# A change to a kernel

A Trainium2 kernel in Tile. Each change is traced through the code before it is run; then its result is given, and at the end why.

## The inputs

From the reference program:

~~~python
D_MODEL = 2048
BATCH = 1
SEQ = 256
DEPTH = 1
HEAD_DIM = 128
ATTN_Q_HEADS = 16
ATTN_KV_HEADS = 4
ATTN_GROUP = ATTN_Q_HEADS // ATTN_KV_HEADS
IDX_HEADS = 16
IDX_DIM = 64
TOPK_MAX = 256
Q_BLOCK = 128
RET_HEADS = 8
RET_QK_DIM = 128
RET_V_DIM = 256
RET_CHUNK = 128
ROPE_BASE = 10000.0
D_FF = 4 * D_MODEL
EPS = 1e-6
ATTN_W = ATTN_Q_HEADS * HEAD_DIM
KV_W = ATTN_KV_HEADS * HEAD_DIM
IDX_Q_W = IDX_HEADS * IDX_DIM
RET_QK_W = RET_HEADS * RET_QK_DIM
RET_V_W = RET_HEADS * RET_V_DIM
IN_SPLITS = (ATTN_W, KV_W, KV_W, IDX_Q_W, IDX_DIM, IDX_HEADS,
             RET_QK_W, RET_QK_W, RET_V_W, RET_V_W, D_MODEL, D_MODEL)
D_IN = ATTN_W + 2 * KV_W + IDX_Q_W + IDX_DIM + IDX_HEADS + 2 * RET_QK_W + 2 * RET_V_W + 2 * D_MODEL
kernel_name = "hybrid_dsa_retention_gated_block"
_drawn_inputs = setup_inputs
def setup_inputs(seed: int = 0) -> dict:
    key = jax.random.key(seed)
    ks = jax.random.split(key, 14)
    def w(k, shape, fan_in):
        return jax.random.normal(k, shape, jnp.float32) * fan_in ** -0.5
    def gain(k, shape):
        return 1.0 + 0.02 * jax.random.normal(k, shape, jnp.float32)
    return {
        "x": jax.random.normal(ks[0], (BATCH, SEQ, D_MODEL), jnp.float32),
        "ln1_g": gain(ks[1], (DEPTH, D_MODEL)),
        "w_in": w(ks[2], (DEPTH, D_MODEL, D_IN), D_MODEL),
        "q_norm_g": gain(ks[3], (DEPTH, HEAD_DIM)),
        "k_norm_g": gain(ks[4], (DEPTH, HEAD_DIM)),
        "ret_gn_g": gain(ks[5], (DEPTH, RET_V_W)),
        "ret_gn_b": 0.02 * jax.random.normal(ks[6], (DEPTH, RET_V_W), jnp.float32),
        "w_up_attn": w(ks[7], (DEPTH, ATTN_W, D_MODEL), ATTN_W),
        "w_up_ret": w(ks[8], (DEPTH, RET_V_W, D_MODEL), RET_V_W),
        "w_out": w(ks[9], (DEPTH, D_MODEL, D_MODEL), D_MODEL),
        "ln2_g": gain(ks[10], (DEPTH, D_MODEL)),
        "w_ff1": w(ks[11], (DEPTH, D_MODEL, D_FF), D_MODEL),
        "w_ff2": w(ks[12], (DEPTH, D_FF, D_MODEL), D_FF),
    }
def setup_inputs(seed=0):
    import zlib
    import numpy as np
    out = dict(_drawn_inputs(seed))
    spreads = {}
    factors = {'ln1_g': 2.672,
     'q_norm_g': 8.0,
     'k_norm_g': 8.0,
     'ret_gn_g': 8.0,
     'ret_gn_b': 8.0,
     'ln2_g': 9.87}
    for name, (base, spread) in spreads.items():
        noise = np.random.default_rng([zlib.crc32(name.encode()), seed]).standard_normal(out[name].shape)
        drawn = base * np.exp(spread * noise) if base else spread * noise
        out[name] = __import__('jax').numpy.asarray(drawn.astype(out[name].dtype))
    for name, factor in factors.items():
        out[name] = (out[name] * factor).astype(out[name].dtype)
    return out
~~~

## The kernel

This version passes the check below. Parts that the changes do not touch are left out, as marked.

~~~python
import math
from contextlib import ExitStack
import numpy as np
import concourse.bass as bass
import concourse.tile as tile
from concourse import mybir
from concourse._compat import with_exitstack
F32 = mybir.dt.float32
F32R = mybir.dt.float32r
I32 = mybir.dt.int32
AF = mybir.ActivationFunctionType
ALU = mybir.AluOpType
AX = mybir.AxisListType
P = 128
D = 2048
S = 256
T = S // P
DK = D // P
BN = 512
HD = 128
NKV = 4
GRP = 4
IH = 16
ID = 64
RH = 8
RD = 128
RV = 256
DFF = 4 * D
KC, HC = 4, 2
FG = 8
NG = DFF // (FG * P)
TOPK = min(256, S // 4)
EPS = 1e-6
BIG = 1e30
GONE = -3e38
OFF_AQ, OFF_AK, OFF_AV, OFF_IQ = 0, 2048, 2560, 3072
OFF_RQ, OFF_RK, OFF_RV, OFF_RG, OFF_GA, OFF_GB = 4176, 5200, 6224, 8272, 10320, 12368
IN = 368
IW = 3 * IN
C_ID = 0
C_CM = 128
C_DEC = 256
C_END = 2304
def constants():
    f = np.float32
    c = np.zeros((P, C_END), f)
    c[:, C_ID:C_ID + P] = np.eye(P, dtype=f)
    i = np.arange(P)
    c[:, C_CM:C_CM + P] = np.where(i[None, :] <= i[:, None], f(-BIG), f(-2 * BIG))
    lg = np.log(1.0 - np.exp2(-5.0 - np.arange(RH))).astype(f)
    diff = (i[None, :] - i[:, None]).astype(f)
    for h in range(RH):
        own, far = (np.exp((lg[h] * d).astype(np.float64)).astype(f) for d in (np.maximum(diff, 0), diff + f(P)))
        d = C_DEC + 2 * h * P
        c[:, d:d + P], c[:, d + P:d + 2 * P] = np.where(diff >= 0, own, f(0)), far
    inv = (10000.0 ** (-np.arange(0, RD, 2, dtype=np.float64) / RD)).astype(f)
    ang = (np.arange(S, dtype=f)[:, None] * inv[None, :]).astype(f).astype(np.float64)
    cos, sin = np.cos(ang).astype(f), np.sin(ang).astype(f)
    tab = np.zeros((P, 2, T, 2, RD), f)
    for k, sc in enumerate((f(1), f(RD ** -0.5))):
        for t in range(T):
            cs, sn = cos[t * P:(t + 1) * P] * sc, sin[t * P:(t + 1) * P] * sc
            tab[:, k, t, 0] = np.concatenate([cs, cs], 1)
            tab[:, k, t, 1] = np.concatenate([-sn, sn], 1)
    return c, tab.reshape(P, -1)
def stream():
    b = []
    def cols(key, off, n):
        b.extend(((key, i), "w_in", 0, DK, off + i * BN, BN) for i in range(n))
# ... lines 70 to 92 left out
HK = DK // 2
QUARTERS = {"A": (0, 0), "B": (0, 1), "C": (HK, 1), "D": (HK, 0)}
X11, X12, X22, G5, G6, G3, G7, X21 = 0, 1, 2, 3, 4, 5, 6, 6
PRODUCTS = ((X11, "A"), (G5, "A"), (G7, "B"), (G3, "C"), (G6, "C"), (X12, "D"), (X22, "D"))
ORDER = (0, 1, 3, 2, 4, 5, 6)
SUMS = {3: ("A", "B", 0), 6: ("A", "B", 1), 9: ("B", "C", 0), 12: ("B", "C", 1),
        15: ("C", "A", 0), 18: ("C", "A", 1), 22: ("D", "C", 0), 25: ("D", "C", 1)}
F2_HALVES = (1, 0)
def merged(g):
    f = iter([("F2", g - 1, i, h, s) for i in range(D // BN) for h in F2_HALVES for s in range(KC // HC)])
    out = []
    for n, p in enumerate(ORDER):
        for h in range(HK // KC):
            out += [("Q", g, n, h, s) for s in range(KC // HC)]
            if g > 1 or (n, h) > (0, 0):
                out.append(next(f))
        if p == 4:
            out.append(next(f))
    return out + list(f)
PAIR = (("UR", 0), ("UR", 1))
PARTS = ((0, 1, 2), (3,))
BESIDE = {"GA": "UA", "GB": "RG"}
def beside(key, u):
    f = iter([((BESIDE[key], 2 * u + i), h, s) for i in (1, 0) for h in range(DK // KC) for s in range(KC // HC)])
    begin = (key, u) == ("GA", 0)
    out = [next(f) for _ in range(4 if begin else 0)]
    for n, p in enumerate(ORDER):
        for h in range(HK // KC):
            out += [("Q", (key, u), n, h, s) for s in range(KC // HC)]
            if not begin or 2 * n + h not in (0, 10, 13):
                out.append(next(f))
        if p == 4:
            out.append(next(f))
    return out + list(f)
@with_exitstack
def block_kernel(ctx, tc, cst, rot, xt, gains, w, x, ret_gn_g, ret_gn_b, out):
    nc = tc.nc
    x, out = x[0], out[0]
    cp = ctx.enter_context(tc.tile_pool(name="cp", bufs=1))
    wp = ctx.enter_context(tc.tile_pool(name="wp", bufs=1))
    rp = ctx.enter_context(tc.tile_pool(name="rp", bufs=1, side="right"))
    sp = ctx.enter_context(tc.tile_pool(name="sp", bufs=1, side="right"))
    px = ctx.enter_context(tc.tile_pool(name="px", bufs=1, side="right"))
    ap = [ctx.enter_context(tc.tile_pool(name="a0", bufs=1)), tc.alloc_tile_pool(name="a1", bufs=1, reuse_waits="tile")]
    ep = tc.alloc_tile_pool(name="ep", bufs=1, side="right", reuse_waits="tile")
    dp = ctx.enter_context(tc.tile_pool(name="dp", bufs=1, space=bass.MemoryType.DRAM))
    PS = {}
    def banks(**n):
        for pool in reversed(list(PS.values())):
            pool.release()
        PS.clear()
        for name, bufs in n.items():
            PS[name] = tc.alloc_tile_pool(name=name + str(len(uid)), bufs=bufs, space=bass.MemoryType.PSUM, reuse_waits="tile")
        uid.append(0)
    uid = [0]
    ONE = dict(pm=4, pt=2, pa=2)
    TWO = dict(pf=4, pq=3, pt=1)
    THREE = dict(pt=1, pq=3, pf=4)
    banks(**ONE)
    W_NORM, W_SOFT, W_GN = 3, 5, 7
    n_stg, n_mid, n_sm = 8, {"ep": 12, "e4": 20}, 24
    late = {"ep": ep, "stg": ep}
    n_stage = [0]
    def nm(s):
        uid[0] += 1
        return f"{s}_{uid[0]}"
    def stage(shape=(P, BN)):
        n_stage[0] += 1
        pool, bufs = (late["stg"], 2) if n_stage[0] % 4 == 0 and "stg" in late else (sp, n_stg - 2)
        return pool.tile(list(shape), F32, tag="stg", name=nm("stg"), bufs=bufs)
    def mid(shape, dtype=F32):
        return late["ep"].tile(list(shape), dtype, tag="mid", name=nm("mid"), bufs=n_mid[late["ep"].name])
    def small(w):
        return sp.tile([P, w], F32, tag="small", name=nm("small"), bufs=n_sm)
    def psum_t():
        return PS["pt"].tile([P, BN], F32, tag="pt", name=nm("pt"))
    def psum_a():
        return PS["pa"].tile([P, BN], F32, tag="pa", name=nm("pa"))
    def act_pair(slot):
        a = ap[slot].tile([P, DK, 2, S], F32R, tag="act", name=nm("act"))
        return a[:, :, 0, :], a[:, :, 1, :], a
    work = []
    def step():
        for g in list(work):
            if next(g, work) is work:
                work.remove(g)
    def drain():
        while work:
            step()
    gT = cp.tile([P, 2 * DK + 2], F32, name="gT")
    nc.scalar.dma_start(gT, gains)
    g1, g2 = gT[:, 0:DK], gT[:, DK:2 * DK]
    gq, gk = gT[:, 2 * DK:2 * DK + 1], gT[:, 2 * DK + 1:2 * DK + 2]
    xts = px.tile([P, DK, S], F32, tag="big2", name="xts")
    nc.scalar.dma_start(xts[:, :1, :], xt[:, :1, :])
    xsb = [stage() for _ in range(T * 4)]
    csb = cp.tile([P, C_DEC], F32, name="csb")
    ident = csb[:, C_ID:C_ID + P]
    cmk = csb[:, C_CM:C_CM + P]
    warm = cp.tile([P, P], F32, name="warm")
    nc.vector.memset(warm, 0.0)
    wps = psum_a()
    for _ in range(11):
        nc.tensor.matmul(wps[:, :P], warm, warm, start=True, stop=True)
    wout = small(8)
    nc.scalar.activation(wout, warm[:, :8], AF.Copy)
    nc.vector.memset(warm, 1.0)
    at, B, use, off = {}, {}, [], 0
    for key, name, _, nk, _, n in stream():
        B[key] = (nk, n)
        for h in range(nk // KC):
            at[key, h] = (w[off:off + KC * P * n].rearrange("(p c n) -> p c n", p=P, c=KC), n)
            if name != "w_ff2" and key[0] not in QUARTERS and key[0] not in BESIDE.values() and key not in PAIR:
                use += [(z, h, s) for s in range(KC // HC) for z in {("AK", 0): (), ("I", 0): (("AK", 0), key)}.get(key, (key,))]
            off += KC * P * n
        if key == ("RG", 3):
            use += [z for gate in BESIDE for u in range(2) for z in beside(gate, u)]
# ... lines 210 to 214 left out
    def tile_of(item):
        if item[0] == "Q":
            return (PRODUCTS[ORDER[item[2]]][1], item[1], item[3]), 0
        if item[0] == "F2":
            return item[:4], 0
        return item[0], item[1]
    def sum_of(item):
        if item[0] == "Q":
            one = SUMS.get(4 * item[2] + 2 * item[3] + item[4])
            if one:
                return [((x, item[1], one[2]), 0) for x in one[:2]]
        return []
# ... lines 227 to 239 left out
    def ring(key):
        return key[0][0] in BESIDE.values() or (key[0][0] == "F2" and key[0][1] < NG - 1)
    LOAD_AHEAD, SPLIT_AHEAD = 8, 2
    HT = KC // HC
    XROWS = (3, 5, 6, 7)
    def load(i):
# ... lines 246 to 250 left out
        else:
            pool, tag, bufs = rp, "raw", 4
            if key[0][0] in QUARTERS:
                phase = type(key[0][1])
                quarter[phase] = quarter.get(phase, 0) + 1
                if (quarter[phase] - 1) % 6 >= 4:
                    pool, tag, bufs = late["f2"], "rawb", 2
            r = raws[key] = pool.tile([P, KC, BN], F32, tag=tag, name=nm("raw"), bufs=bufs)
        if i >= 2 * DK // KC:
            nc.sync.dma_start(r[:, :, :n], src)
        elif i % 2:
            (one, n0), k = at[loads[i - 1]], i // 2 * KC
            pieces = ((0, 1), (1, 1), (2, 2)) if i == 1 else ((0, 2), (2, 2))
            for c0, c in pieces:
                if k + c0:
# ... lines 266 to 273 left out
    def split(i):
        item = use[i]
        key, h = tile_of(item), item[-1]
        raw, n = raws[key], at[key][1]
        if sum_of(item):
            one, two = (raws[z] for z in sum_of(item))
            nc.vector.tensor_tensor(one, one, two, op=ALU.add)
        pool, bufs = wp, 3
        if i % 4 == 3 and "f1" in late and (late["f1_to"] is None or i < late["f1_to"]):
            pool, bufs = late["f1"], 1
            fourth.add(i)
        hi = pool.tile([P, HC, BN], F32R, tag="whi", name=nm("whi"), bufs=bufs)
        lo = pool.tile([P, HC, BN], F32R, tag="wlo", name=nm("wlo"), bufs=bufs)
        for c0, nk in ((0, 1), (1, 1)) if i < 4 else ((0, HC),):
            src = raw[:, h * HC + c0:h * HC + c0 + nk, :n]
            a, b = hi[:, c0:c0 + nk, :n], lo[:, c0:c0 + nk, :n]
            nc.scalar.activation(a, src, AF.Copy)
            nc.vector.tensor_tensor(b, src, a.bitcast(F32), op=ALU.subtract)
        parts[i] = (hi, lo)
    def room(i):
        return not ring(loads[i]) or second_w[0] - n_second[0] // HT < 2
    def depth(i):
        j = i + (3 - i) % 4
        return SPLIT_AHEAD + (j in fourth or (j == i + 3 and "f1" in late and (late["f1_to"] is None or j < late["f1_to"])))
    def ahead(i):
        for _ in range(2):
            while next_load[0] < len(loads) and first_use[next_load[0]] <= i + LOAD_AHEAD and room(next_load[0]):
                load(next_load[0])
                next_load[0] += 1
            while next_split[0] < min(len(use), i + depth(i) + 1):
                n_second[0] += ring(tile_of(use[next_split[0]]))
                split(next_split[0])
                next_split[0] += 1
    def weights(what):
        i = now[0]
        assert use[i] == what, (use[i], what)
        now[0] += 1
        ahead(i)
        return parts.pop(i)
    def run_block(key, act, before=None, ps=None, k0=0, k1=None):
        nk, n = B[key]
        ps = ps or [PS["pm"].tile([P, BN], F32, tag="pm", name=nm("pm")) for _ in range(T)]
        for k in range(k0, k1 or nk):
            if k % HC == 0:
                ws = weights((key, k // KC, k % KC // HC))
            if before:
                before(k)
            step()
            products(ps, [p[:, :n] for p in (ws[0][:, k % HC], ws[1][:, k % HC])], [act(k, t) for t in range(T)], k == 0, k == nk - 1)
        return [p[:, :n] for p in ps]
    def products(ps, ws, xs, first, last, skip=False):
        hi, lo = ws
        for p, (h, l) in zip(ps, xs):
            d = p[:, :hi.shape[-1]]
            nc.tensor.matmul(d, h, hi, start=first, stop=False, skip_group_check=skip)
            nc.tensor.matmul(d, h, lo, start=False, stop=False, skip_group_check=skip)
            nc.tensor.matmul(d, l, hi, start=False, stop=last, skip_group_check=skip)
    def of(a):
        return lambda k, t: tuple(z[:, k, t * P:(t + 1) * P] for z in a[:2])
    def rsqrt(v, n, mul):
        a, y, u = small(n), small(n), small(n)
        nc.vector.tensor_scalar(a, v, mul, EPS, op0=ALU.mult, op1=ALU.add)
        nc.vector.tensor_scalar(y.bitcast(I32), a.bitcast(I32), -0.5, float(0x5F3759DF), op0=ALU.mult, op1=ALU.add)
        for _ in range(3):
            nc.vector.tensor_tensor(u, y, y, op=ALU.mult)
            nc.vector.scalar_tensor_tensor(u, u, -0.5, a, op0=ALU.mult, op1=ALU.mult)
            nc.vector.scalar_tensor_tensor(y, u, 1.5, y, op0=ALU.add, op1=ALU.mult)
        return y
    def split_into(act, k0, nk, t, ps):
        src = ps.rearrange("p (c i) -> p c i", c=nk)
        hi = act[0][:, k0:k0 + nk, t * P:(t + 1) * P]
        lo = act[1][:, k0:k0 + nk, t * P:(t + 1) * P]
        nc.scalar.activation(hi, src, AF.Copy)
        nc.vector.tensor_tensor(lo, src, hi.bitcast(F32), op=ALU.subtract)
    def transpose_in(act, k0, t, src, wait=2):
        for _ in range(wait):
            yield
        ps = psum_t()
        for c in range(4):
            nc.tensor.transpose(ps[:, c * P:(c + 1) * P], src[:, c * P:(c + 1) * P], ident)
        split_into(act, k0, 4, t, ps)
    hT = act_pair(0)
    ss1 = small(T * 4)
    def prepare(k):
        for c in range(k + 2 if k else 0, min(k + 3, DK)):
            g, src = g1[:, c:c + 1], xts[:, c, :]
            nc.scalar.activation(hT[0][:, c, :], src, AF.Copy, scale=g)
            nc.vector.scalar_tensor_tensor(hT[1][:, c, :], src, g, hT[0][:, c, :].bitcast(F32),
                                           op0=ALU.mult, op1=ALU.subtract)
    def squares(k):
        if k == 6:
            nc.sync.dma_start(csb, cst[:, :C_DEC])
        for i in {8: (0, 1), 10: (2, 3), 11: (4, 5), 13: (6, 7)}.get(k, ()):
            nc.scalar.activation(xsb[i], xsb[i], AF.Square, accum_out=ss1[:, i:i + 1])
    psK, psI = ([PS["pm"].tile([P, BN], F32, tag="pm", name=nm("pm")) for _ in range(T)] for _ in range(2))
    for k in range(0, DK, HC):
        run_block(("AK", 0), of(hT), before=lambda c: (prepare(c), squares(c)), ps=psK, k0=k, k1=k + HC)
        psI = run_block(("I", 0), of(hT), ps=psI, k0=k, k1=k + HC)
    ss = small(T)
    nc.vector.tensor_reduce(ss, ss1.rearrange("p (t i) -> p t i", t=T), axis=AX.X, op=ALU.add)
    r1 = cp.tile([P, T], F32, name="r1")
    nc.vector.tensor_copy(r1, rsqrt(ss, T, 1.0 / D))
    rows = [r1[:, t:t + 1] for t in range(T)]
    rho = cp.tile([P, 1], F32, name="rho")
    nc.vector.reciprocal(rho, rows[0])
    nc.vector.tensor_tensor(rho, rho, rows[1], op=ALU.mult)
    def evict(dst, ps, t, func=AF.Copy):
        nc.scalar.activation(dst, ps, func, scale=rows[t])
    def evicted(ps, t):
        a = stage()
        evict(a, ps, t)
        return a
    def head_squares(ps):
        hs = small(4 * T)
        for t in range(T):
            sq = stage()
            for h in range(4):
                c = slice(h * HD, (h + 1) * HD)
                nc.scalar.activation(sq[:, c], ps[t][:, c], AF.Square, scale=rows[t], accum_out=hs[:, 4 * t + h:4 * t + h + 1])
        return hs
    def scaled_heads(ps, hs):
        r = rsqrt(hs, 4 * T, 1.0 / HD)
        for t in range(T):
            z = r[:, 4 * t:4 * t + 4]
            late["scaled_r"] = nc.vector.tensor_scalar(z, z, rows[t], None, op0=ALU.mult).ins
        yield
        normed = []
        for t in range(T):
            a = stage()
            for h in range(4):
                c = slice(h * HD, (h + 1) * HD)
                nc.scalar.activation(a[:, c], ps[t][:, c], AF.Copy, scale=r[:, 4 * t + h:4 * t + h + 1])
            normed.append(a)
        return normed
    def row_heads(tiles):
        hs = small(4 * T)
        for t, a in enumerate(tiles):
            sq = stage()
            nc.scalar.activation(sq, a, AF.Square)
            nc.vector.tensor_reduce(hs[:, 4 * t:4 * t + 4], sq.rearrange("p (h d) -> p h d", h=4), axis=AX.X, op=ALU.add)
# ... lines 414 to 420 left out
    def heads_T(norm, dsts, g, wait):
        tiles = yield from norm
        for _ in range(wait):
            yield
        for t, a in enumerate(tiles):
            pst = psum_t()
            for h in range(4):
                nc.tensor.transpose(pst[:, h * P:(h + 1) * P], a[:, h * P:(h + 1) * P], ident)
            pst, dst = pst.rearrange("p (h i) -> p h i", h=4), dsts[t]
            if isinstance(dst, list):
                nc.scalar.activation(dst[0], pst, AF.Copy, scale=g)
                nc.vector.scalar_tensor_tensor(dst[1], pst, g, dst[0].bitcast(F32), op0=ALU.mult, op1=ALU.subtract)
            else:
                nc.scalar.activation(dst, pst, AF.Copy, scale=g)
            yield
    kT = ep.tile([P, NKV, S], F32, tag="kT", name="kT")
    vv = px.tile([P, 2, T, NKV * HD], F32R, tag="big2", name="vv")
    work.append(heads_T(row_heads([evicted(psK[t], t) for t in range(T)]), [kT[:, :, t * P:(t + 1) * P] for t in range(T)], gk, 2 * W_NORM))
    iqs = ep.tile([P, T, IW], F32, tag="big", name="iqs")
    for i in range(3):
        ps = run_block(("I", i), of(hT)) if i else psI
        for t in range(T):
            evict(iqs[:, t, i * IN:(i + 1) * IN], ps[t], t)
    mb = []
    def indexer():
        ik2 = mid([P, T, 2, ID])
        iw = cp.tile([P, T, IH], F32, name="iw")
        nc.vector.tensor_copy(ik2, iqs[:, :, IH * ID:IH * ID + ID].unsqueeze(2).to_broadcast([P, T, 2, ID]))
        nc.vector.tensor_scalar(iw, iqs[:, :, IH * ID + ID:IW], IH ** -0.5, None, op0=ALU.mult)
        iqT = ep.tile([P, IH // 2, S], F32, tag="a1", name="iqT")
        ikT = mid([P, S])
        yield
        for c in range(0, IH // 2, 2):
            ps = psum_t()
            for a in range(2):
                for t in range(T):
                    nc.tensor.transpose(ps[:, (2 * a + t) * P:(2 * a + t + 1) * P], iqs[:, t, (c + a) * P:(c + a + 1) * P], ident)
            nc.scalar.activation(iqT[:, c:c + 2, :], ps.rearrange("p (a s) -> p a s", a=2), AF.Copy)
            yield
        ps = psum_t()
        for t in range(T):
            nc.tensor.transpose(ps[:, t * P:(t + 1) * P], ik2[:, t].rearrange("p a b -> p (a b)"), ident)
        nc.vector.tensor_copy(ikT, ps[:, :S])
        yield
        yield
        def logits(t, h0):
            n = (t + 1) * P
            per = BN // n
            banks = [z() for z in (psum_a, psum_t) for _ in range(2)]
            for a in range(2 * per):
                for e in range(2):
                    c = a % per * n
                    nc.tensor.matmul(banks[a // per * 2 + e][:, c:c + n],
                                     iqT[e * ID:(e + 1) * ID, h0 // 2 + a, t * P:(t + 1) * P],
                                     ikT[e * ID:(e + 1) * ID, :n], start=True, stop=True)
            rl = [stage() for _ in banks]
            for r, b in zip(rl, banks):
                nc.scalar.activation(r, b, AF.Relu)
            return [rl[a // per * 2 + e][:, a % per * n:(a % per + 1) * n] for a in range(2 * per) for e in range(2)]
        sc = [mid([P, (t + 1) * P]) for t in range(T)]
        for t, h0 in ((0, 0), (1, 0), (1, IH // 2)):
            heads = logits(t, h0)
            yield
            for h, src in enumerate(heads, h0):
                if h == 0:
                    nc.vector.tensor_scalar(sc[t], src, iw[:, t, h:h + 1], None, op0=ALU.mult)
                else:
                    nc.vector.scalar_tensor_tensor(sc[t], src, iw[:, t, h:h + 1], sc[t], op0=ALU.mult, op1=ALU.add)
                if h % 4 == 3:
# ... lines 490 to 502 left out
        for t in range(T):
            n = (t + 1) * P
            m = ep.tile([P, n], F32, tag=f"mb{t}", name=f"mb{t}")
# ... lines 506 to 518 left out
    def attend(j, ps, hs):
        qT = [mid([P, GRP, P]), [mid([P, GRP, P], F32R) for _ in range(2)]]
        yield
        yield from heads_T(scaled_heads(ps, hs), qT, gq, W_NORM + (j == 0))
        for t in range(T):
            work.append(attend_tile(j, t, qT[t]))
    def attend_tile(j, t, qT):
        while len(mb) < T:
            yield
        if "keys" not in late:
            keys = late["keys"] = ep.tile([P, 2, NKV, S], F32R, tag="a1", name="keys")
            nc.scalar.activation(keys[:, 0], kT, AF.Copy)
            with tc.issue_after(late["scaled_r"]):
                nc.vector.tensor_tensor(keys[:, 1], kT, keys[:, 0].bitcast(F32), op=ALU.subtract)
            yield
        keys = late["keys"]
        n = (t + 1) * P
        per = BN // n
        mx, sm = small(GRP), small(GRP)
        scs = []
        for h0 in range(0, GRP, per):
            s = mid([P, per, n])
            ps = psum_a()
            for a in range(per):
                d = ps[:, a * n:(a + 1) * n]
                if t:
                    products([d], [keys[:, z, j, :] for z in range(2)], [[z[:, h0 + a, :] for z in qT]], True, True)
                else:
                    nc.tensor.matmul(d, qT[:, h0 + a, :], kT[:, j, :n], start=True, stop=True)
            nc.vector.tensor_tensor(s, ps.rearrange("p (a s) -> p a s", a=per),
                                    mb[t].unsqueeze(1).to_broadcast([P, per, n]), op=ALU.add)
            m, z = mx[:, h0:h0 + per], sm[:, h0:h0 + per]
            nc.vector.tensor_reduce(m, s, axis=AX.X, op=ALU.max)
            nc.vector.tensor_scalar(m, m, -scale, None, op0=ALU.mult)
            for a in range(per):
                nc.scalar.activation(s[:, a, :], s[:, a, :], AF.Exp, bias=m[:, a:a + 1], scale=scale,
                                     accum_out=z[:, a:a + 1])
            nc.vector.reciprocal(z, z)
            nc.vector.tensor_tensor(s, s, z.unsqueeze(2).to_broadcast([P, per, n]), op=ALU.mult)
            scs.append(s)
            yield
        for _ in range(W_SOFT):
            yield
        pTs = []
        for c in range(t + 1):
            ps = psum_t()
            for h in range(GRP):
                nc.tensor.transpose(ps[:, h * P:(h + 1) * P], scs[h // per][:, h % per, c * P:(c + 1) * P], ident)
            pT = [mid([P, BN], F32R) for _ in range(2)]
            nc.scalar.activation(pT[0], ps, AF.Copy)
            nc.vector.tensor_tensor(pT[1], ps, pT[0].bitcast(F32), op=ALU.subtract)
            pTs.append(pT)
            yield
        yield
        po = psum_a()
        for c, pT in enumerate(pTs):
            products([po], pT, [tuple(vv[:, a, c, j * HD:(j + 1) * HD] for a in range(2))], c == 0, c == t)
        split_into(oT, GRP * j, GRP, t, po)
    for j in range(NKV):
        ps = run_block(("AQ", j), of(hT))
        hs = head_squares(ps)
        if j:
            drain()
        work.append(attend(j, ps, hs))
    rqkd = dp.tile([P, 2, 2, T, BN], F32, name="rqkd")
    mgd, sgbd, sgd = (dp.tile([P, T, D], F32, name=z) for z in ("mgd", "sgbd", "sgd"))
    late["n_rot"] = late["scaled"] = 0
    def rotated(a, t, which, i):
        last = (which, i) == (1, 1)
        for _ in range(6 if which == i == 0 else 2 * t if last else 0):
            yield
        b, c = stage(), stage()
        av, cv = (z.rearrange("p (h s d) -> p h s d", h=4, s=2) for z in (a, c))
        tb = late["rtab"][:, which, t]
        nc.vector.tensor_tensor(b.rearrange("p (h d) -> p h d", h=4), a.rearrange("p (h d) -> p h d", h=4),
                                tb[:, 0].unsqueeze(1).to_broadcast([P, 4, RD]), op=ALU.mult)
        yield
        for s in range(2):
            nc.vector.tensor_tensor(cv[:, :, s, :], av[:, :, 1 - s, :],
                                    tb[:, 1, s * 64:(s + 1) * 64].unsqueeze(1).to_broadcast([P, 4, 64]), op=ALU.mult)
        late["n_rot"] += last
        yield
        nc.vector.tensor_tensor(b, b, c, op=ALU.add)
        yield
        for _ in range(3):
            yield
        pst = psum_t()
        for h in range(4):
            nc.tensor.transpose(pst[:, h * P:(h + 1) * P], b[:, h * P:(h + 1) * P], ident)
        nc.scalar.activation(c, pst, AF.Copy)
        nc.gpsimd.dma_start(rqkd[:, which, i, t], c)
    def forms_h():
        diag, ps = stage((P, P)), psum_t()
        nc.vector.tensor_scalar(diag, ident, rho, None, op0=ALU.mult)
        nc.tensor.matmul(ps[:, :P], warm, diag, start=True, stop=True)
        ratio = e2.tile([P, P], F32, name="ratio")
        nc.scalar.activation(ratio, ps[:, :P], AF.Copy)
        yield
        X2 = late["X2"] = gp.tile([P, 2, HK, P], F32, tag="g3", name="X2")
        X1, tmp = (e2.tile([P, HK, P], F32, name=nm("X1")) for _ in range(2))
        def whole(d, t, half):
            hi, lo = (hT[a][:, half * HK:half * HK + HK, t * P:(t + 1) * P].bitcast(F32) for a in range(2))
            nc.vector.tensor_tensor(d, hi, lo, op=ALU.add)
        def put(g, d, a, b):
            nc.vector.tensor_tensor(d, a, b, op=ALU.subtract)
            nc.scalar.activation(g[0], d, AF.Copy)
            yield
            nc.vector.tensor_tensor(g[1], d, g[0].bitcast(F32), op=ALU.subtract)
            for _ in range(5):
                yield
        for half in range(2):
            whole(X2[:, half], 1, half)
            yield
            for q in range(0, HK, 4):
                z = X2[:, half, q:q + 4]
                nc.vector.tensor_tensor(z, z, ratio.unsqueeze(1).to_broadcast([P, 4, P]), op=ALU.mult)
                yield
        late["X2 made"] = True
        whole(X1, 0, 0)
        for _ in range(2):
            yield
        yield from put([G[:, 2, a] for a in range(2)], tmp, X2[:, 0], X1)
        yield from put([G[:, 0, a] for a in range(2)], tmp, X2[:, 0], X2[:, 1])
        yield from put([G[:, 1, a] for a in range(2)], X1, X1, tmp)
        whole(tmp, 0, 1)
        for _ in range(2):
            yield
        while late["scaled"] < 4:
            yield
        late["G3"] = gp.tile([P, 2, HK, P], F32R, tag="g3", name="G3")
        yield from put([late["G3"][:, a] for a in range(2)], tmp, tmp, X1)
        late["forms"] = True
    def scaled(b):
        assert late["X2 made"]
        late["scaled"] = b + 1
        z = late["X2"][:, b // 2, b % 2 * 4:b % 2 * 4 + 4]
        hi, lo = (hT[a][:, 4 * b:4 * b + 4, P:] for a in range(2))
        nc.scalar.activation(hi, z, AF.Copy)
        nc.vector.tensor_tensor(lo, z, hi.bitcast(F32), op=ALU.subtract)
    for which, key in ((0, "RQ"), (1, "RK")):
        for i in range(2):
            last = (which, i) == (1, 0)
            ps = run_block((key, i), of(hT), before=(lambda k: scaled(k // 4 - 1) if k in (4, 8, 12) else None) if last else None)
            if which == i == 0:
                drain()
                ep.release()
                gp = tc.alloc_tile_pool(name="gp", bufs=1, reuse_waits="tile")
                spare = [gp.tile([P, HC, BN], F32R, tag=z, name="spare_" + z) for z in ("whi", "wlo")]
                G = gp.tile([P, 3, 2, HK, P], F32R, name="G")
                late["stg"] = e2 = tc.alloc_tile_pool(name="e2", bufs=1, side="right", reuse_waits="tile")
                del late["stg"]
                late["rtab"] = e2.tile([P, 2, T, 2, RD], F32, name="rtab")
                late["rawc"] = px.tile([P, 2, KC, BN], F32, tag="big2", name="rawc")
                nc.gpsimd.dma_start(late["rtab"].rearrange("p a b c d -> p (a b c d)"), rot)
            for t in range(T):
                work.append(rotated(evicted(ps[t], t), t, which, i))
            if which == i == 0:
                work.append(forms_h())
            if last:
                scaled(3)
                rows[1] = rows[0]
# ... lines 680 to 683 left out
    def form_h(f, k):
        if f == G3:
            return tuple(late["G3"][:, a, k, :] for a in range(2))
        if f >= G5:
            f -= f > G3
            return tuple(G[:, f - G5, a, k, :] for a in range(2))
        t, k0 = {X11: (0, 0), X12: (0, HK), X22: (1, HK)}[f]
        return tuple(hT[a][:, k0 + k, t * P:(t + 1) * P] for a in range(2))
    def first(item, b, e, form, put):
        _, g, n, h, s = item
# ... lines 694 to 698 left out
        if own:
            b[p] = PS["pq"].tile([P, BN], F32, tag="pq", name=nm("pq"))
# ... lines 701 to 706 left out
        if p in (0, 1, 2):
            e[p] = stage()
            nc.scalar.activation(e[p], b[p], AF.Copy)
        elif p == 4:
            e["u"] = stage()
            add(e["u"], b[2], e[0], ALU.subtract)
            add(e[2], e["u"], e[2], ALU.subtract)
# ... lines 714 to 721 left out
    def branch(item, act):
        (_, i), h, s = item
        ws = weights(item)
        step()
        if (h, s) == (0, 0):
            acc[i] = [PS["pf"].tile([P, BN], F32, tag="pf", name=nm("pf")) for _ in range(T)]
        for c in range(HC):
            k = h * KC + s * HC + c
            products(acc[i], (ws[0][:, c], ws[1][:, c]), [act(k, t) for t in range(T)], k == 0, k == DK - 1)
    def gated(u, done, ready):
        for t, i in list(ready):
            if done[i] == DK // HC:
                z = ready.pop((t, i))
                nc.vector.tensor_tensor(z, acc[2 * u + i][t], z, op=ALU.mult)
                nc.gpsimd.dma_start(mgd[:, t, (2 * u + i) * BN:(2 * u + i + 1) * BN], z)
    def silu(i):
        for t in range(T):
            z = stage()
            evict(z, acc[i][t], t, AF.Sigmoid)
            nc.vector.scalar_tensor_tensor(z, acc[i][t], rows[t], z, op0=ALU.mult, op1=ALU.mult)
            nc.gpsimd.dma_start(sgd[:, t, i * BN:(i + 1) * BN], z)
    for gate, u in ((z, u) for z in BESIDE for u in range(2)):
        b, e, ready, done = {}, {}, {}, [0, 0]
        def put(*ys):
            for (t, i), z, src in ys:
                evict(z, src, t, AF.Sigmoid)
                if gate == "GA":
                    ready[t, i] = z
                else:
                    nc.gpsimd.dma_start(sgbd[:, t, (2 * u + i) * BN:(2 * u + i + 1) * BN], z)
        for item in beside(gate, u):
            if item[0] == "Q":
                if "f2" not in late:
                    while late["n_rot"] < T or "forms" not in late:
                        step()
                    e2.release()
                    late["f2"] = e3 = tc.alloc_tile_pool(name="e3", bufs=1, side="right", reuse_waits="tile")
                first(item, b, e, form_h, put)
            else:
                branch(item, of(oT if gate == "GA" else hT))
                i = item[0][1] - 2 * u
                done[i] += 1
# ... lines 764 to 774 left out
    late["ep"] = late["stg"] = e4 = tc.alloc_tile_pool(name="e4", bufs=1, side="right", reuse_waits="tile")
    rqT = e4.tile([P, RH, S], F32, tag="rqT", name="rqT")
    rk = px.tile([P, RH * (S + 2 * P)], F32, tag="big2", name="rk")
    rkT = rk[:, :RH * S].rearrange("p (h s) -> p h s", h=RH)
    dec = rk[:, RH * S:].rearrange("p (h z i) -> p h z i", h=RH, z=2)
    def split_pair(dst, src):
        nc.scalar.activation(dst[0], src, AF.Copy)
        nc.vector.tensor_tensor(dst[1], src, dst[0].bitcast(F32), op=ALU.subtract)
    def decayed(j, am):
        h0 = 2 * j
        for _ in range(16 if j == 0 else 1):
            yield
        psA = [psum_a() for _ in range(T)]
        for t, ps in enumerate(psA):
            n = S - t * P
            for a in range(2):
                nc.tensor.matmul(ps[:, a * n:(a + 1) * n], rkT[:, h0 + a, t * P:(t + 1) * P], rqT[:, h0 + a, t * P:], start=True, stop=True)
        for t, ps in enumerate(psA):
            w = T - t
            z = stage()[:, :2 * w * P]
            four = lambda y: y.rearrange("p (a z i) -> p a z i", a=2, z=w)
            nc.vector.tensor_tensor(four(z), four(ps[:, :2 * w * P]), dec[:, h0:h0 + 2, :w], op=ALU.mult)
            split_pair(am[t], z)
    def retain(j, gb, rv, sg, am):
        for _ in range(2):
            yield
        ys = []
        for t in range(T):
            psy = psum_a()
            for a in range(2):
                c = slice(a * RV, (a + 1) * RV)
                for u in range(t + 1):
                    m = slice((a * (T - u) + t - u) * P, (a * (T - u) + t - u + 1) * P)
                    products([psy[:, c]], [v[:, c] for v in rv[u]], [[z[:, m] for z in am[u]]], u == 0, u == t)
            y = stage()
            nc.scalar.activation(y, psy, AF.Copy)
            ys.append(y)
            yield
        yield from normed(j, ys, gb, sg)
    def normed(j, ys, gb, sg):
# ... lines 815 to 826 left out
        for t in range(T):
# ... lines 828 to 835 left out
            nc.vector.tensor_tensor(y, y, sg[t], op=ALU.mult)
            work.append(transpose_in(rT, 4 * j, t, y, W_GN))
    for j in range(4):
        if j < 2:
            i = j
            for t in range(T):
                for which, dst in enumerate((rqT, rkT)):
                    nc.gpsimd.dma_start(dst[:, 4 * i:4 * i + 4, t * P:(t + 1) * P], rqkd[:, which, i, t].rearrange("p (h s) -> p h s", h=4))
            nc.gpsimd.dma_start(dec[:, 4 * i:4 * i + 4], cst[:, C_DEC + 8 * i * P:C_DEC + 8 * (i + 1) * P].rearrange("p (h z d) -> p h z d", h=4, z=2))
        gb, sg = [], []
        for src in (ret_gn_g, ret_gn_b):
            g = mid([P, BN])
            nc.gpsimd.dma_start(g, src[:, j * BN:(j + 1) * BN].to_broadcast([P, BN]))
            gb.append(g)
        for t in range(T):
            z = mid([P, BN])
            nc.gpsimd.dma_start(z, sgd[:, t, j * BN:(j + 1) * BN])
            sg.append(z)
        am = [[mid([P, BN], F32R) for _ in range(2)]]
# ... lines 855 to 867 left out
    def gates(i):
        ms = [mid([P, BN]) for _ in range(T)]
        for t, m in enumerate(ms):
            nc.gpsimd.dma_start(m, mgd[:, t, i * BN:(i + 1) * BN])
            nc.gpsimd.dma_start(sgb[:, t, i * BN:(i + 1) * BN], sgbd[:, t, i * BN:(i + 1) * BN])
        return ms
    for _, i in PAIR:
        if pair:
            sgb = px.tile([P, T, D], F32, tag="big2", name="sgb")
# ... lines 877 to 879 left out
    for i in range(4):
        ms = mss[i] if i in pair else gates(i)
        ps = run_block(("UR", i), of(rT), ps=pair.get(i), k0=len(PARTS[0]) * KC if i in pair else 0)
        for t, m in enumerate(ms):
            g = sgb[:, t, i * BN:(i + 1) * BN]
# ... lines 885 to 887 left out
    x2 = px.tile([P, T, D], F32, tag="big2", name="x2")
# ... lines 889 to 894 left out
    late["f1"] = ctx.enter_context(tc.tile_pool(name="f1", bufs=1, reuse_waits="tile"))
    late["f2"] = ctx.enter_context(tc.tile_pool(name="f2", bufs=1, side="right", reuse_waits="tile"))
    late["stg"] = late["f2"]
    sums = dp.tile([P, T, D], F32, name="sums")
    ss2 = cp.tile([P, T * 4], F32, name="ss2")
    xf = late["f1"].tile([P, 2, len(PRODUCTS), HK, P], F32R, tag="xf", name="xf")
    xr = [late["f2"].tile([P, T, HK, P], F32, tag="rawb", name=nm("xr"), bufs=2) for _ in range(2)]
    def both(i, src, n=1, cols=slice(None)):
        hi, lo = (xf[:, a, i:i + n, cols, :] for a in range(2))
        nc.scalar.activation(hi, src, AF.Copy)
        nc.vector.tensor_tensor(lo, src, hi.bitcast(F32), op=ALU.subtract)
    def next_norm(i):
        xs = []
        for t in range(T):
            a = stage()
            nc.scalar.activation(a, x2[:, t, i * BN:(i + 1) * BN], AF.Copy, scale=rs[:, t:t + 1])
            xs.append(a)
        yield
        half, c0 = divmod(4 * i, HK)
        for k in range(0, 4, 2):
            ps = psum_t()
            for c in range(2):
                for t in range(T):
                    nc.tensor.transpose(ps[:, (2 * c + t) * P:(2 * c + t + 1) * P], xs[t][:, (k + c) * P:(k + c + 1) * P], ident)
            for c in range(2):
                nc.scalar.activation(xr[half][:, :, c0 + k + c, :], ps[:, c * S:(c + 1) * S].rearrange("p (t s) -> p t s", t=T),
                                     AF.Copy, scale=g2[:, 4 * i + k + c:4 * i + k + c + 1])
            yield
        for t in range(T):
            both(((X11, X21), (X12, X22))[half][t], xr[half][:, t:t + 1, c0:c0 + 4, :], 1, slice(c0, c0 + 4))
    def forms():
        late["rawc"] = px.tile([P, 2, KC, BN], F32, tag="big2", name="rawc")
# ... lines 927 to 930 left out
        for _ in range(5):
# ... lines 932 to 934 left out
        for _ in range(5):
# ... lines 936 to 938 left out
        for _ in range(5):
# ... lines 940 to 942 left out
    for i in range(4):
        ps = run_block(("O", i), of(mT))
        for t in range(T):
            z = x2[:, t, i * BN:(i + 1) * BN]
            nc.vector.tensor_tensor(z, ps[t], z, op=ALU.add)
            junk = stage()
            nc.scalar.activation(junk, z, AF.Square, accum_out=ss2[:, 4 * t + i:4 * t + i + 1])
            nc.scalar.dma_start(sums[:, t, i * BN:(i + 1) * BN], z)
        if i == 2:
            ss = small(T)
            nc.vector.tensor_reduce(ss, ss2.rearrange("p (t i) -> p t i", t=T)[:, :, :3], axis=AX.X, op=ALU.add)
            rs = cp.tile([P, T], F32, name="rs")
# ... lines 955 to 959 left out
    q2 = cp.tile([P, T], F32, name="q2")
    def norm_end():
        yield from next_norm(3)
        yield from forms()
        ss = small(T)
        nc.vector.tensor_reduce(ss, ss2.rearrange("p (t i) -> p t i", t=T), axis=AX.X, op=ALU.add)
        rec = small(T)
        nc.vector.reciprocal(rec, rs)
        nc.vector.tensor_tensor(rec, rec, rsqrt(ss, T, 1.0 / D), op=ALU.mult)
        nc.vector.tensor_tensor(q2, rec, rec, op=ALU.mult)
    work.append(norm_end())
    def squared(y, src):
        nc.scalar.activation(y, src, AF.Relu)
        nc.scalar.activation(y, y, AF.Square)
        return y
    def put(*new):
        for (t, i), z, src in new:
            ys[t, i] = squared(z, src)
        for (t, i), _, _ in new:
            hidden(g, t, i)
    def form(f, k):
        return tuple(xf[:, a, f, k, :] for a in range(2))
    def hidden(g, t, i):
        work.append(transpose_in([z[:, g % 2 * FG:] for z in hid[:2]], 4 * i, t, ys.pop((t, i))))
    blocks = ((X11, X21), (X12, X22))
    ys = {}
    for i in (1, 0):
        ps = run_block(("F1", i), lambda k, t: form(blocks[k // HK][t], k % HK))
        for t in range(T):
            ys[t, i] = squared(stage(), ps[t])
            if i:
                hidden(0, t, i)
# ... lines 992 to 996 left out
    def last_block(ws, h, s):
# ... lines 998 to 1002 left out
        for t, cols, items in ends:
            ps, z = (z[t][:, cols] for z in (acc[i], acc["x", i]))
            if cols.start:
                ps = PS["pq"].tile([P, BN], F32, tag="pq", name=nm("pq"))[:, cols]
# ... lines 1007 to 1013 left out
    def second(item):
        _, g, i, h, s = item
        ws = weights(item)
        step()
        if (h, s) == (F2_HALVES[0], 0):
            acc[i] = [PS["pf"].tile([P, BN], F32, tag="pf", name=nm("pf")) for _ in range(T)]
            if g == NG - 1:
                acc["x", i] = [stage() for _ in range(T)]
                for t in range(T):
                    nc.sync.dma_start(acc["x", i][t], sums[:, t, i * BN:(i + 1) * BN])
# ... lines 1024 to 1031 left out
        if (h, s) == (F2_HALVES[-1], HT - 1):
            for t in range(T):
                if g < NG - 1:
                    z = late["f2"].tile([P, BN], F32, tag="ev", name=nm("ev"), bufs=2)
                    nc.scalar.activation(z, ps[t], AF.Copy, scale=q2[:, t:t + 1])
                    nc.gpsimd.dma_start(sums[:, t, i * BN:(i + 1) * BN], z, accum_op=ALU.add)
                else:
                    z = acc["x", i][t]
                    nc.vector.scalar_tensor_tensor(z, ps[t], q2[:, t:t + 1], z, op0=ALU.mult, op1=ALU.add)
# ... lines 1041 to 1043 left out
    for g in range(1, NG):
        b, e = {}, {}
        for item in merged(g):
            if item[0] == "F2":
                second(item)
            else:
                first(item, b, e, form, put)
    while now[0] < len(use):
        second(use[now[0]])
    banks()
_INS = ["x", "ret_gn_g", "ret_gn_b"]
_OUTS = [((1, S, D), "float32")]
def kernel(**inputs):
# ... lines 1057 to 1062 left out
    tiles = []
    for _, name, k0, nk, c0, n in stream():
# ... lines 1065 to 1069 left out
    for name, a in named:
        a = np.ascontiguousarray(a)
        arrays[f"in_{name}_dram"] = a
        args.append(nc.dram_tensor(f"in_{name}_dram", a.shape, mybir.dt.from_np(a.dtype), kind="ExternalInput").ap())
    for i, (shape, dtype) in enumerate(_OUTS):
        dt = mybir.dt.from_np(np.dtype(dtype))
        args.append(nc.dram_tensor(f"out_{i}_dram", shape, dt, kind="ExternalOutput").ap())
    with tile.TileContext(nc) as tc:
# ... lines 1078 to 1082 left out
~~~

## The check

Each version is built for the chip and then run in the instruction-level simulator with its race detector on. The run must end, and the outputs must be finite and agree with the reference within bounds. A version can fail by a data race, a semaphore race, a deadlock, NaN or inf, wrong values, a read of memory that it has not written, or a refusal by the build. The simulator fills memory that was never written with NaN and refuses most reads of bytes that still belong to an earlier tile. Tile gives a tile its slot at its first write; tiles of one tag take their slots in the order in which the code first writes them, while other ready work may be reordered; a deadlock over slots is found when the kernel is built. The race detector takes semaphore waits and drains, with what follows from them, as order. Queue order serves between TensorE's matmuls and transposes, except in the row-tile case below; on another engine it does not order a compute instruction's write after an earlier compute instruction's read, whatever the distance. It also counts as data races, when nothing orders them, two engines on one PSUM bank and 32-partition quadrant, reads included; two matmuls from different row tiles of one tiling mode into one bank and quadrant; and two Pool instructions in which different Q7 cores both read or both write the same 16 partitions, the cores being counted from each operand's start partition. A wait on an engine's compute instruction covers its earlier compute instructions. Most reads of SBUF or PSUM bytes last written under another tensor's name are refused, padding included.

## Change 1, to the kernel above

~~~diff
--- before.py
+++ after.py
@@ -8,6 +8,7 @@
 F32 = mybir.dt.float32
 F32R = mybir.dt.float32r
 I32 = mybir.dt.int32
+U16 = mybir.dt.uint16
 AF = mybir.ActivationFunctionType
 ALU = mybir.AluOpType
 AX = mybir.AxisListType
@@ -149,7 +150,7 @@
     TWO = dict(pf=4, pq=3, pt=1)
     THREE = dict(pt=1, pq=3, pf=4)
     banks(**ONE)
-    W_NORM, W_SOFT, W_GN = 3, 5, 7
+    W_NORM, W_SOFT, W_GN, W_CROSS = 3, 5, 7, 8
     n_stg, n_mid, n_sm = 8, {"ep": 12, "e4": 20}, 24
     late = {"ep": ep, "stg": ep}
     n_stage = [0]
@@ -345,6 +346,10 @@
         lo = act[1][:, k0:k0 + nk, t * P:(t + 1) * P]
         nc.scalar.activation(hi, src, AF.Copy)
         nc.vector.tensor_tensor(lo, src, hi.bitcast(F32), op=ALU.subtract)
+    def interleaved(a):
+        return a.bitcast(U16).rearrange("p (j h) -> p h j", h=2)
+    def planes(a):
+        return a.bitcast(U16).rearrange("p (h j) -> p h j", h=2)
     def transpose_in(act, k0, t, src, wait=2):
         for _ in range(wait):
             yield
@@ -585,7 +590,7 @@
     late["n_rot"] = late["scaled"] = 0
     def rotated(a, t, which, i):
         last = (which, i) == (1, 1)
-        for _ in range(6 if which == i == 0 else 2 * t if last else 0):
+        for _ in range(2 * t if last else (6, 3, 0)[2 * which + i]):
             yield
         b, c = stage(), stage()
         av, cv = (z.rearrange("p (h s d) -> p h s d", h=4, s=2) for z in (a, c))
@@ -600,13 +605,23 @@
         yield
         nc.vector.tensor_tensor(b, b, c, op=ALU.add)
         yield
-        for _ in range(3):
-            yield
-        pst = psum_t()
-        for h in range(4):
-            nc.tensor.transpose(pst[:, h * P:(h + 1) * P], b[:, h * P:(h + 1) * P], ident)
-        nc.scalar.activation(c, pst, AF.Copy)
-        nc.gpsimd.dma_start(rqkd[:, which, i, t], c)
+        if last:
+            for _ in range(3):
+                yield
+            pst = psum_t()
+            for h in range(4):
+                nc.tensor.transpose(pst[:, h * P:(h + 1) * P], b[:, h * P:(h + 1) * P], ident)
+            nc.scalar.activation(c, pst, AF.Copy)
+            nc.gpsimd.dma_start(rqkd[:, which, i, t], c)
+            return
+        halves = e2.tile([P, BN], F32, tag="halves", name=nm("halves"), bufs=2)
+        yield
+        nc.scalar.activation(planes(halves), interleaved(b), AF.Copy)
+        nc.scalar.dma_start_transpose(c.bitcast(U16).rearrange("p (n r) -> p n r", r=P), halves.bitcast(U16))
+        for _ in range(W_CROSS):
+            yield
+        nc.scalar.activation(interleaved(b), planes(c), AF.Copy)
+        nc.gpsimd.dma_start(rqkd[:, which, i, t], b)
     def forms_h():
         diag, ps = stage((P, P)), psum_t()
         nc.vector.tensor_scalar(diag, ident, rho, None, op0=ALU.mult)
~~~

### Trace

1. The hunks in order.
- Hunk 1 adds the name `U16`.
- Hunk 2 adds `W_CROSS = 8`, a count of yields.
- Hunk 3 adds two views of a [128, 512] F32 tile: `interleaved` (uint16, "p (j h) -> p h j") and `planes` (uint16, "p (h j) -> p h j").
- Hunk 4 changes the opening yields of `rotated`.
- Hunk 5 keeps the TensorE transpose through `pt` only for `last`. The other blocks get a new tag `halves` in pool `e2` (bufs=2), two ScalarE uint16 copies, one `nc.scalar.dma_start_transpose` into `c`, and a store of `b` to `rqkd`.

2. Opening yields. `(6, 3, 0)[2 * which + i]` gives 6 for (0,0), 3 for (0,1) and 0 for (1,0). Index 3 belongs to (1,1), which is `last` and takes `2 * t`, so the tuple is never overrun. Only (0,1) changes, from 0 to 3.

3. Index trace. `b` as uint16 is [128, 1024], and element 2j+h is half h of word j, j in 0..511.
- First copy: `halves16[p, h*512 + j] = b16[p, 2j+h]`. Both views have shape [128, 2, 512].
- Transpose: the source is [128, 1024] and the destination `c16` is [128, 8, 128]. The shapes fit `c16[p', n, r] = halves16[r, n*128 + p']`. How the builder maps a 3-D destination is not printed, so this reading rests on the shapes.
- With n = 4h + head, `planes(c)[p', h, head*128 + r]` is half h of `b[r, head*128 + p']`.
- Second copy: `b[p', head*128 + r]` gets both halves of the old `b[r, head*128 + p']`.
- Sample: head 3, r=127, p'=0 uses n=3 and n=7, source columns 384 and 896, which are the two halves of old word 384 of row 127.

This equals the old layout `pst[:, h*P:(h+1)*P]`, which the reader of `rqkd` takes as "p (h s) -> p h s".

4. Do bit patterns survive `AF.Copy` on uint16? ScalarE computes in fp32, and every integer 0..65535 is exact there. No half is read as a float, so NaN-looking halves are plain integers. The Trainium skill, "SBUF — State Buffer", records a ScalarE Copy on SBUF measured only for bfloat16, and does not say that uint16 is refused. Legality here rests on the operands: SBUF on both sides, 2-byte aligned, dim 0 stepping one row, inner steps 2, 1 and 512 inside a 1024-element row. A builder refusal stays a residual risk.

5. Is the transposing DMA legal? The Trainium skill, "DMA: Bandwidth & Descriptors", asks for an SP or ACT queue, an SBUF destination, a 2-byte type (it names bf16 and fp16), partitions in multiples of 16 and 32-byte alignment. The queue is `nc.scalar`, `c` is an SBUF `stage()` tile, there are 128 partitions, source and destination types are equal, and each block starts at n*256 bytes. uint16 has the width but is not named, a second residual risk. The page warns of two transposing streams in flight. All six new transposes come from the ACT queue, one stream, and no other printed line transposes by DMA. Part of `load` is left out.

6. Who writes before each read? `halves` is written whole by the first copy before the DMA reads it. `c` was written by the two `cv` products and read by `tensor_tensor(b, b, c)`; the DMA then overwrites all 8×128 elements. The DMA follows the first copy, which reads `b` from that add, so the add is complete. The second copy overwrites `b` after the first copy read it on the same engine. Queue order does not cover that, but the chain first copy → DMA → second copy does, through the DMA's completion wait on `c`. Every link is an access to a pool tile through a view, which Tile tracks.

7. Does `e2.release()` come before a use of `halves`? The release follows `while late["n_rot"] < T or "forms" not in late`. `n_rot` counts only (1,1), which allocates no `halves`. Block (1,0) is appended before `run_block(("RK",1))`, which steps 16 times. With wait 0: step 1 writes `b`, step 2 `cv`, step 3 the add, step 4 allocates `halves`, step 5 traces the copy and the transpose, step 13 the second copy and the store. All lie within the 16 steps. For (0,0) the transpose is at step 11 and the end at step 19, the third step of the next block. For (0,1) the same points are 8 and 16. Every user of `halves` is traced before the release.

8. Slots of `halves`. Two slots, written t=0 then t=1 per block. The third tile needs the first released, which needs only the transpose of (0,0), traced 13 steps earlier and dependent on nothing later. No cycle forms there.

9. Slots of `stg`. After `del late["stg"]`, until `late["stg"]` is set again, every `stage()` comes from `sp` with `n_stg - 2` = 6 slots. One block holds a, b, c for two values of t, exactly 6. `a` is last read by the `cv` products. Number the steps from the start of RQ1.
- (0,0): a evicted at 0, b written at 7, c at 8, a freed after 8, b and c freed at 19. `diag` lives only at step 1.
- (0,1): a evicted after step 16. Live tiles are b and c of (0,0), four, plus two a, which is 6 and fits. b is written at 20 and c at 21, after the frees at 19. With the old wait of 0 they would come at 17 and 18; the new 3 is what avoids that. They end at 32.
- (1,0): a evicted after 32, with everything of (0,1) finished. b at 33, c at 34, end at 45.
- (1,1): a evicted after 48, on the old path.

The peak is 6 against 6 slots. Does the ScalarE queue block? The evictions after step 16 use the two slots freed at step 8, so they do not stand before the second copies of step 19 waiting on them. The VectorE writes at steps 20 and 21 wait on the second copies and the gpsimd stores traced at 19, which depend on no later work. Lines 680 to 683 are left out.

10. Space. `e2` grows by 2 × 2048 bytes per partition, on top of `rtab` 4096, `ratio` 512, and `X1` and `tmp` at 4096 each: 12800 becomes 16896. `e3`, which replaces `e2`, takes `rawb` at 2 × 8192 = 16384, so `e2` is 512 bytes above a size that side holds later. The full total cannot be formed with the left-out allocations, so a small space risk remains.

11. The removed block took the four transposes, the `pt` tile and the ScalarE eviction. Its waits were on `b`, `pst` and `c` only. The store now depends on the second copy, and the readers of `rqkd` depend on the stores through the DRAM tile. PSUM use falls.

12. Weighing. No printed line yields a race, a slot cycle or a wrong index. The residual risks, in order of being met, are a build refusal of uint16 on the transposing DMA or the ScalarE copy, SBUF space, and then the block mapping of the 3-D destination. The riskiest new access is the longer hold of `b` and `c` in the six `stg` slots, which ends with second copies and stores that depend on no later work. The forecast is a pass.

Verdict before the run: it passes the check (chance of passing: 77 in 100).

### Result

The version passed the check. It also gave the right result on a Trainium2 chip.

## Why change 1 passed

A near version deadlocked:

~~~text
DeadlockException: Deadlock detected!
Tile rk_5490 (needed by I-5495, InstDMACopy from kernel.py::852) is waiting for a slot of tag 'big2' of pool 'px' (bufs=1); all of that tag's slots are held by rawc_2453.
Tile stg_485_2652 (needed by I-2663, InstTensorTensor from kernel.py::602) is waiting for a slot of tag 'stg' of pool 'sp' (bufs=6); all of that tag's slots are held by stg_472_2601, stg_474_2605, stg_477_2638, stg_478_2640, stg_484_2651, stg_486_2654.
Tile whi_565_3102 (needed by I-3104, InstActivation from kernel.py::291) is waiting for a slot of tag 'whi' of pool 'gp' (bufs=1); all of that tag's slots are held by whi_551_3020.
[cut]
~~~

From that version to this one:

~~~diff
--- before.py
+++ after.py
@@ -591,5 +591,5 @@
     def rotated(a, t, which, i):
         last = (which, i) == (1, 1)
-        for _ in range(6 if which == i == 0 else 2 * t if last else 0):
+        for _ in range(2 * t if last else (6, 3, 0)[2 * which + i]):
             yield
         b, c = stage(), stage()
@@ -606,14 +606,21 @@
         nc.vector.tensor_tensor(b, b, c, op=ALU.add)
         yield
-        for _ in range(3):
-            yield
-        halves, turned = stage(), stage()
+        if last:
+            for _ in range(3):
+                yield
+            pst = psum_t()
+            for h in range(4):
+                nc.tensor.transpose(pst[:, h * P:(h + 1) * P], b[:, h * P:(h + 1) * P], ident)
+            nc.scalar.activation(c, pst, AF.Copy)
+            nc.gpsimd.dma_start(rqkd[:, which, i, t], c)
+            return
+        halves = e2.tile([P, BN], F32, tag="halves", name=nm("halves"), bufs=2)
+        yield
         nc.scalar.activation(planes(halves), interleaved(b), AF.Copy)
-        nc.scalar.dma_start_transpose(turned.bitcast(U16).rearrange("p (c r) -> p c r", r=P), halves.bitcast(U16))
+        nc.scalar.dma_start_transpose(c.bitcast(U16).rearrange("p (n r) -> p n r", r=P), halves.bitcast(U16))
         for _ in range(W_CROSS):
             yield
-        z = stage()
-        nc.scalar.activation(interleaved(z), planes(turned), AF.Copy)
-        nc.gpsimd.dma_start(rqkd[:, which, i, t], z)
+        nc.scalar.activation(interleaved(b), planes(c), AF.Copy)
+        nc.gpsimd.dma_start(rqkd[:, which, i, t], b)
     def forms_h():
         diag, ps = stage((P, P)), psum_t()
~~~

The tightest place is tag `stg` in pool `sp`. After `del late["stg"]`, until `late["stg"]` is set again, every `stage()` draws on `n_stg - 2` = 6 slots. The rule, from the checker and the message: a tile gets its slot at its first write, and a cycle over slots stops the build.

In the near version each `rotated` call took `halves, turned = stage(), stage()` and `z = stage()` besides `a`, `b` and `c`, six tiles per call, and block (0,1) opened with no wait. Its message shows "stg_485_2652", needed by an InstTensorTensor, waiting while six tiles hold all slots. The message names line 602. Counted from the hunk heads, where 591 is `def rotated` and 606 is `tensor_tensor(b, b, c)`, that line is the `cv` product, the first write of a `c` in `rotated`. The `big2` and `whi` waits are likely downstream; the message is cut. That build gave no program.

This version takes `halves` from `e2` with `bufs=2`, transposes into `c` and writes back into `b`, so a call uses three `stg` tiles. `b` and `c` of (0,0) are held to step 19. The two `a` of (0,1), evicted after step 16, fill the six slots. The 3 in `(6, 3, 0)[2 * which + i]` puts the next `b` at step 20. Which edit alone would suffice is not run.

The trace in hindsight. The forecast was right. Step 9 decided it: six slots, a peak of 6, and second copies and stores that depend on no later work.

That the 3 alone averts a deadlock is not run; the near version also held three more tiles per call. Step 3 guessed the mapping of the 3-D destination from shapes. Step 5 rested on left-out `load`, step 9 on left-out lines after the loop, and step 10 could not form the total. The build settles uint16 legality and SBUF space. The right result on the chip settles the mapping and the uint16 copies for these inputs.

To carry over. When a change lengthens how long tiles of a shared tag live, or adds tiles to that tag inside interleaved generators, number the steps and count the live tiles at each first write against `bufs`.
